# A change to a kernel

A Trainium2 kernel in Tile. Each change is traced through the code before it is run; then its result is given, and at the end why.

## The inputs

From the reference program:

~~~python
D_MODEL = 1024
BATCH = 1
SEQ = 256
DEPTH = 2
N_HEADS = 16
HEAD_DIM = D_MODEL // N_HEADS
MOBA_BLOCK = 256
MOBA_TOPK = 3
Q_CHUNK = 32
ROPE_THETA = 10000.0
RWKV_HEAD = 64
RWKV_HEADS = D_MODEL // RWKV_HEAD
DECAY_LORA = 64
AAA_LORA = 64
GATE_LORA = 128
LNX_EPS = 64e-5
D_FF = ((8 * D_MODEL // 3 + 127) // 128) * 128
CONV_WIDTH = 3
N_MIXERS = 2
N_ATTN_LAYERS = (DEPTH + N_MIXERS - 1) // N_MIXERS
N_RWKV_LAYERS = DEPTH // N_MIXERS
RMS_EPS = 1e-6
kernel_name = 'moba_rwkv7_convffn_hybrid'
_first_inputs = setup_inputs
_narrow_inputs = setup_inputs
~~~

The reference program's inputs, by name, type and shape:

~~~text
x: float32 [1, 256, 1024]
norm_mix: float32 [2, 1024]
norm_ffn: float32 [2, 1024]
norm_final: float32 [1024]
attn_w_qkv: float32 [1, 1024, 3072]
attn_w_o: float32 [1, 1024, 1024]
rwkv_mu: float32 [1, 6, 1024]
rwkv_w_rkv: float32 [1, 3, 1024, 1024]
rwkv_w0: float32 [1, 1024]
rwkv_w1: float32 [1, 1024, 64]
rwkv_w2: float32 [1, 64, 1024]
rwkv_a0: float32 [1, 1024]
rwkv_a1: float32 [1, 1024, 64]
rwkv_a2: float32 [1, 64, 1024]
rwkv_g1: float32 [1, 1024, 128]
rwkv_g2: float32 [1, 128, 1024]
rwkv_k_k: float32 [1, 1024]
rwkv_k_a: float32 [1, 1024]
rwkv_r_k: float32 [1, 16, 64]
rwkv_lnx_w: float32 [1, 1024]
rwkv_lnx_b: float32 [1, 1024]
rwkv_w_o: float32 [1, 1024, 1024]
ffn_w_gate: float32 [2, 1024, 2816]
ffn_w_up: float32 [2, 1024, 2816]
ffn_conv_w: float32 [2, 3, 2816]
ffn_conv_b: float32 [2, 2816]
ffn_w_down: float32 [2, 2816, 1024]
~~~

## The kernel

This version passes the check below. Parts that the changes do not touch are left out, as marked.

~~~python
import math
from contextlib import ExitStack, nullcontext
from itertools import chain
import concourse.bass as bass
import concourse.tile as tile
from concourse import mybir
F32 = mybir.dt.float32
F32R = mybir.dt.float32r
I32 = mybir.dt.int32
AF = mybir.ActivationFunctionType
OP = mybir.AluOpType
AX = mybir.AxisListType.X
S, D, H, N, FF = 256, 1024, 16, 64, 2816
KT, FT, C = D // 128, FF // 128, 128
NB = 15
RMS_EPS, LNX_EPS = 1e-6, 64e-5
DEC = math.exp(-0.5)
NEG = -1e30
VEC = {}
_o = 0
for _n, _w in (("mix0", 8), ("mix1", 8), ("ffn0", 8), ("ffn1", 8), ("final", 8), ("mu", 48), ("w0", 8), ("a0", 8),
               ("k_k", 8), ("k_a", 8), ("r_k", 8), ("lnx_w", 8), ("lnx_b", 8), ("cw0", 66), ("cw1", 66),
               ("cb0", 22), ("cb1", 22)):
    VEC[_n] = _o
    _o += _w
NVEC = _o
CON = {}
_o = 0
for _n, _w in (("ident", 128), ("ones", 128), ("mean", 1), ("head", 128), ("sel", 2),
               ("amask", 384), ("lt", 128), ("le", 128), ("cos", 128), ("sin", 128)):
    CON[_n] = _o
    _o += _w
NCON = _o
class Ring:
    def __init__(self, tl, n, width):
        self.tl, self.n, self.w, self.i = tl, n, width, 0
    def next(self):
        i = self.i % self.n
        self.i += 1
        return self.tl[:, i * self.w:(i + 1) * self.w]
def weave(gens, *others):
    gens, others, live = list(gens), list(others), []
    while gens or live or others:
        if gens:
            live.append(gens.pop(0))
        for group in (live, others):
            for g in list(group):
                try:
                    next(g)
                except StopIteration:
                    group.remove(g)
class Trunk:
    def __init__(self, ctx, tc, a):
        self.tc, self.nc, self.a = tc, tc.nc, a
        nc = self.nc
        pool = lambda n, b, **k: ctx.enter_context(tc.tile_pool(name=n, bufs=b, **k))
        self.cst = pool("cst", 1)
        self.rawp = pool("rawp", 4)
        self.wp = pool("wp", 4)
        self.bp = pool("bp", NB)
        self.wk = pool("wk", 2)
        self.psum = pool("psum", 4, space=bass.MemoryType.PSUM)
        self.h = self.cst.tile([128, KT, S], F32, name="h")
        self.con = self.cst.tile([128, NCON], F32, name="con")
        self.vec = self.cst.tile([128, NVEC], F32, name="vec")
        self.eps = self.cst.tile([128, 3], F32, name="eps")
        nc.vector.memset(self.eps[:, 0:1], RMS_EPS)
        nc.vector.memset(self.eps[:, 1:2], LNX_EPS)
    def table(self, func, after):
        self.nc.scalar.activation(self.eps[:, 2:3], after[:, 0:1], func, scale=0.0)
    def b(self, shape, dt=F32, name="b"):
        return self.bp.tile(shape, dt, name=name, tag="b")
    def acc(self, shape):
        return self.psum.tile(shape, F32, name="acc", tag="acc")
    def pt(self, shape):
        return self.psum.tile(shape, F32, name="pt", tag="pt", bufs=2)
    def pu(self, shape):
        return self.psum.tile(shape, F32, name="pu", tag="pu", bufs=2)
    def t1(self, name="t1"):
        return self.wk.tile([128, S], F32, name=name, tag="t1", bufs=4)
    def t2(self, name="t2"):
        return self.wk.tile([128, 2, S], F32, name=name, tag="t2", bufs=3)
    def v(self, name, i):
        o = VEC[name] + i
        return self.vec[:, o:o + 1]
    def c(self, name, lo=0, n=128):
        o = CON[name] + lo
        return self.con[:, o:o + n]
    def raw(self):
        return self.rawp.tile([128, 1024], F32, name="raw")
    def pieces(self, dram, n, own=0, after=False, fine=0):
        for i in range(n):
            raw = self.raw()
            t = (self.b if i >= n - own else self.wp.tile)([128, 2, 1024], F32R, name="whl")
            w = 512 if i < fine else 1024
            for o in range(0, 1024, w):
                r = raw[:, o:o + w]
                with self.tc.issue_after(self.dma.ins) if after else nullcontext():
                    self.dma = self.nc.sync.dma_start(r, dram[i // 2][:, i % 2 * 1024 + o:i % 2 * 1024 + o + w])
                self.split_act(t[:, 0, o:o + w], t[:, 1, o:o + w], r)
            yield t[:, 0], t[:, 1]
    def split_act(self, hi, lo, src):
        return self.nc.scalar.copy(hi, src), self.nc.vector.tensor_sub(lo, src, hi.bitcast(F32))
    def mm3(self, out, lh, ll, rh, rl, start, stop):
        mm = self.nc.tensor.matmul
        mm(out, lhsT=lh, rhs=rh, start=start, stop=False, skip_group_check=True)
        mm(out, lhsT=lh, rhs=rl, start=False, stop=False, skip_group_check=True)
        mm(out, lhsT=ll, rhs=rh, start=False, stop=stop, skip_group_check=True)
    def begin(self, gname, split=True, tok=False):
        self.g, self.tok = gname, tok
        self.ss = self.wk.tile([128, S], F32, name="ss")
        self.xhi = self.xlo = None
        if split:
            self.xhi = self.b([128, KT, S], F32R, "xhi")
            self.xlo = self.b([128, KT, S], F32R, "xlo")
        self.hg = self.b([128, KT, S], name="hg") if gname == "final" else None
    def finish(self, kt):
# ... lines 118 to 129 left out
        else:
            self.s7 = self.wk.tile([128, S], F32, name="s7", bufs=1)
# ... lines 132 to 134 left out
    def rstd_tok(self):
        nc = self.nc
        ps = self.pt([128, 2])
        part = [self.ss] if self.tok else [self.ss, self.s7]
        for t in range(2):
            for i, z in enumerate(part):
                nc.tensor.matmul(ps[:, t:t + 1], lhsT=z[:, t * 128:t * 128 + 128], rhs=self.c("mean", 0, 1),
                                 start=t == i == 0, stop=i == len(part) - 1, skip_group_check=True)
        r = self.wk.tile([128, 2], F32, name="rtok")
        nc.scalar.activation(r, ps, AF.Sqrt, bias=self.eps[:, 0:1])
        nc.vector.reciprocal(r, r)
        return r
    def rstd(self):
        r = self.rstd_tok()
        ps = self.pt([128, S])
        for t in range(2):
            self.nc.tensor.transpose(ps[:, t * 128:t * 128 + 128], r[:, t:t + 1].to_broadcast([128, 128]),
                                     self.c("ident"))
        return ps
    def out_proj(self, w, gname, split=True):
        nc = self.nc
        ps = []
        late = []
        for kt in range(KT):
# ... lines 159 to 185 left out
        self.first = []
        for lo, n in ((0, 1), (1, 1), (2, 2), (4, 2), (6, 2)):
# ... lines 188 to 193 left out
    def attention(self, nxt="ffn0"):
        nc = self.nc
        xhi, xlo = self.xhi, self.xlo
        V = self.b([128, 2, D], name="V")
# ... lines 198 to 201 left out
        wq, first = self.wq, self.first
        qk = {}
        rt = cs = None
        def unit(g, t):
# ... lines 206 to 217 left out
            if rt is None:
                rt = self.rstd_tok()
                self.table(AF.Exp, rt)
                cs = self.wk.tile([128, 2, 2, 64], F32, name="cs", bufs=1)
# ... lines 222 to 245 left out
                    nc.tensor.transpose(tp[:, j], rot[tt][:, j * 128:j * 128 + 128], self.c("ident"))
                nc.scalar.copy(qk[g][:, t, :, tt * 128:tt * 128 + 128], tp)
        def soft(j):
# ... lines 249 to 258 left out
            st = self.wk.tile([128, 4, 2, 2], F32, name="st", bufs=4)
# ... lines 260 to 275 left out
                    nc.tensor.transpose(tp[:, i], p[:, e, i * 128:i * 128 + 128], self.c("ident"))
                hd = 2 * j + e
                nc.scalar.copy(ptb[hd // 5][:, hd % 5], tp.rearrange("p a b -> p (a b)"))
            if j == H // 2 - 1:
                self.table(AF.Sqrt, p[:, 1])
        def mix(kt):
            po = self.pu([128, S])
            for e in range(2):
                hd, o = 2 * kt + e, slice(64 * e, 64 * e + 64)
                vv = slice(hd * 64, hd * 64 + 64)
                p = ptb[hd // 5][:, hd % 5]
                nc.tensor.matmul(po[o], lhsT=V[:, 0, vv], rhs=p[:, :256], start=True, stop=False,
                                 skip_group_check=True)
                nc.tensor.matmul(po[o, 128:], lhsT=V[:, 1, vv], rhs=p[:, 256:], start=False, stop=True,
                                 skip_group_check=True)
            self.split_act(oh[:, kt], ol[:, kt], po)
            return oh[:, kt], ol[:, kt]
        units = chain.from_iterable(unit(g, t) for g, t in ((1, 0), (1, 1), (0, 2), (1, 2)))
        for _ in chain(unit(0, 0), unit(0, 1)):
            pass
        z = []
        def early():
            for _ in range(13):
                yield
            for kt in range(4):
                z.append(mix(kt))
                yield
        oh = self.b([128, KT, S], F32R, "oh")
        ol = self.b([128, KT, S], F32R, "ol")
        weave(chain.from_iterable((soft(j), iter(())) for j in range(H // 2)), units, early())
        wo = self.out_proj(self.pieces(self.a["wo0"], KT, own=4), nxt)
        next(wo)
        for kt in range(KT):
# ... lines 309 to 311 left out
    def ffn(self, l, nxt, split=True, ahead=iter(())):
        nc = self.nc
        xhi, xlo = self.xhi, self.xlo
        rs = self.wk.tile([128, S], F32, name="rs", bufs=1)
# ... lines 316 to 321 left out
        for f in range(FT):
# ... lines 323 to 332 left out
            nc.scalar.activation(t, g[:, 0, 2:], AF.Identity, scale=cw(2), bias=self.v(f"cb{l}", f))
            nc.vector.scalar_tensor_tensor(t, g[:, 0, 1:S + 1], cw(1), t, op0=OP.mult, op1=OP.add)
            nc.vector.scalar_tensor_tensor(t, g[:, 0, 0:S], cw(0), t, op0=OP.mult, op1=OP.add)
            nc.scalar.activation(t, t, AF.Silu)
            nc.vector.tensor_mul(t, t, g[:, 1, 2:])
            self.split_act(hh[f // 8][0][:, f % 8], hh[f // 8][1][:, f % 8], t)
        self.table(AF.Sqrt, t)
        self.begin(nxt, split)
        w = self.pieces(self.a[f"wd{l}"], FT)
        blk = 0
        for fo in range(KT):
            ps = self.acc([128, S])
            for f in range(FT):
                if blk % 8 == 0:
                    hi, lo = next(w)
                    if blk >= 56 and blk % 16 == 8:
                        next(ahead, None)
                k = slice(blk % 8 * 128, blk % 8 * 128 + 128)
                blk += 1
                self.mm3(ps, hi[:, k], lo[:, k], hh[f // 8][0][:, f % 8], hh[f // 8][1][:, f % 8],
                         f == 0, f == FT - 1)
            nc.vector.tensor_add(self.h[:, fo], self.h[:, fo], ps)
            self.finish(fo)
    def keys_ahead(self):
        for w in self.pieces(self.a["wk"], KT, own=KT, after=True):
            self.ahead.append(w)
            yield
    def rwkv(self, nxt="ffn1"):
        nc, a, tc = self.nc, self.a, self.tc
        mm = nc.tensor.matmul
        ident, sel = self.c("ident"), self.c("sel", 0, 2)
        headr = self.wk.tile([128, 128], F32R, name="headr", bufs=1)
        nc.gpsimd.tensor_copy(headr, self.c("head"))
        wk = self.ahead
        l1 = self.b([128, 2, KT, 128], name="l1")
        nc.sync.dma_start(l1[:, 0], a["w1a1"])
        nc.sync.dma_start(l1[:, 1], a["g1"])
        omk = self.wk.tile([128, KT], F32, name="omk", bufs=1)
        nc.vector.tensor_scalar(omk, self.vec[:, VEC["k_a"]:VEC["k_a"] + KT], -1.0, 1.0, op0=OP.mult, op1=OP.add)
        rs = self.rstd()
        self.table(AF.Sigmoid, rs)
        xn = self.b([128, KT, S + 1], name="xn")
        nc.gpsimd.memset(xn[:, :, 0:1], 0.0)
        xx = self.b([128, KT, S], name="xx")
        def mix(dst, n, kt):
            return nc.vector.scalar_tensor_tensor(dst, xx[:, kt], self.v("mu", n * 8 + kt), xn[:, kt, 1:],
                                                  op0=OP.mult, op1=OP.add)
        def hilo():
            return self.b([128, KT, S], F32R, "mhi"), self.b([128, KT, S], F32R, "mlo")
        def mix2(x, n, kt):
            t = self.t1("mx")
            return mix(t, n, kt), *self.split_act(x[0][:, kt], x[1][:, kt], t)
        xk = hilo()
        pk = []
        pwa, pg = self.pt([128, S]), self.pu([128, S])
        l2 = xv = None
        for kt in range(KT):
            with tc.issue_after(first[0].ins) if kt == 1 else nullcontext():
                nc.vector.scalar_tensor_tensor(xn[:, kt, 1:], self.h[:, kt], self.v("mix1", kt), rs,
                                               op0=OP.mult, op1=OP.mult)
            nc.vector.tensor_sub(xx[:, kt], xn[:, kt, :S], xn[:, kt, 1:])
            first = mix2(xk, 2, kt)
            for fo in range(KT):
                if kt == 0 and fo % 2 == 0:
                    pk.append(self.acc([128, 2, S]))
                f = slice(fo * 128, fo * 128 + 128)
                self.mm3(pk[fo // 2][:, fo % 2], wk[kt][0][:, f], wk[kt][1][:, f], xk[0][:, kt], xk[1][:, kt],
                         kt == 0 and fo % 2 == 0, kt == 7)
            for i, n in enumerate((1, 4)):
                t = self.t1("mx")
                mix(t, n, kt)
                o = slice(64 * i, 64 * i + 64)
                mm(pwa[o], lhsT=l1[:, 0, kt, o], rhs=t, start=kt == 0, stop=kt == 7, skip_group_check=True)
            t = self.t1("mx")
            mix(t, 5, kt)
            mm(pg, lhsT=l1[:, 1, kt], rhs=t, start=kt == 0, stop=kt == 7)
            if kt == 0:
                l2 = self.b([128, 2, D], name="l2")
                nc.sync.dma_start(l2[:, 0], a["w2a2"])
                nc.sync.dma_start(l2[:, 1], a["g2"])
                xv = hilo()
            split = mix2(xv, 3, kt)
            if kt == 3:
                cut = split
        wv = self.pieces(a["wv"], KT)
        with tc.issue_after(cut[1].ins), tc.issue_after(cut[2].ins):
            wv0 = [next(wv) for _ in range(4)]
        lt = self.wk.tile([128, S], F32, name="lt", bufs=1)
        nc.scalar.activation(lt[:64], pwa[:64], AF.Tanh)
        nc.scalar.copy(lt[64:], pwa[64:])
        gt = self.wk.tile([128, S], F32, name="gt", bufs=1)
        nc.scalar.activation(gt, pg, AF.Sigmoid)
        KK = self.b([128, KT, S], name="KK")
        for p in range(4):
            nc.vector.tensor_copy(KK[:, 2 * p:2 * p + 2], pk[p])
        A = self.b([128, KT, S], name="A")
        cm = self.b([128, KT, 2, C + 1], name="cm")
        nc.gpsimd.memset(cm[:, :, :, 0:1], 0.0)
        KE = self.b([128, KT, S], name="KE")
        E2 = self.b([128, KT, 2, C], name="E2")
        E1, E2f = cm, E2.rearrange("p k c t -> p k (c t)")
        mid = self.wk.tile([128, KT, 2], F32, name="mid", bufs=1)
        fac = self.wk.tile([128, KT], F32, name="fac", bufs=1)
        for p in range(4):
            j = slice(2 * p, 2 * p + 2)
            pw, pa = self.pt([128, 2, S]), self.pu([128, 2, S])
            for e in range(2):
                fo = 2 * p + e
                f = slice(fo * 128, fo * 128 + 128)
                mm(pw[:, e], lhsT=l2[:64, 0, f], rhs=lt[:64], start=True, stop=True)
                mm(pa[:, e], lhsT=l2[64:, 0, f], rhs=lt[64:], start=True, stop=True)
            for e in range(2):
                fo = 2 * p + e
                sg = self.t1("sg")
                nc.scalar.activation(sg, pw[:, e], AF.Sigmoid, bias=self.v("w0", fo))
                sig = nc.scalar.activation(A[:, fo], pa[:, e], AF.Sigmoid, bias=self.v("a0", fo))
                for c in range(2):
                    nc.vector.tensor_tensor_scan(cm[:, fo, c, 1:], self.c("ones"), sg[:, c * C:c * C + C], 0.0,
                                                 op0=OP.mult, op1=OP.add)
            t = self.t2("ke")
            for e in range(2):
                fo = 2 * p + e
                nc.vector.tensor_scalar(t[:, e], A[:, fo], self.v("k_a", fo), omk[:, fo:fo + 1],
                                        op0=OP.mult, op1=OP.add)
            nc.vector.tensor_mul(KE[:, j], t, KK[:, j])
            nc.vector.tensor_copy(mid[:, j], cm[:, j, :, C // 2])
            nc.vector.tensor_sub(cm[:, j], cm[:, j], mid[:, j, :, None].to_broadcast([128, 2, 2, C + 1]))
        nc.vector.tensor_add(fac, cm[:, :, 0, C], mid[:, :, 1])
        def prod(dst, mask, x, y, q, new):
            ps = [n([128, 4, 128]) for n in new]
            for i in range(4):
                j, t = 2 * q + i // 2, slice(i % 2 * C, i % 2 * C + C)
                for e in range(2):
                    o = slice(64 * e, 64 * e + 64)
                    mm(ps[e][:, i], lhsT=x[o, j, t], rhs=y[o, j, t], start=True, stop=True)
            for e in range(2):
                if mask is None:
                    nc.scalar.copy(dst[e], ps[e])
                else:
                    m = self.c(mask).bitcast(I32)[:, None, :].to_broadcast([128, 4, 128])
                    nc.vector.copy_predicated(dst[e], m, ps[e])
        def at(k, c):
            return k // 4 * 8 + k % 2 * 4 + k // 2 % 2 * 2 + c
        def four(x, q):
            return [x[q // 2][:, i:i + 4] for i in (q % 2 * 8, q % 2 * 8 + 4)]
        def square(zero=True):
            t = [self.b([128, 16, 128], name="sqr") for _ in range(2)]
            if zero:
                for z in t:
                    nc.gpsimd.memset(z, 0.0)
            return t
        TT = square(False)
        Bh, Kt, Kh = A, KK, KE
        rn = self.wk.tile([128, 2, 16], F32, name="rn", bufs=1)
        def sums(dst, x):
            for e in range(2):
                for tt in range(2):
                    mm(dst[:, tt, 2 * e:2 * e + 2], lhsT=x[:, e, tt * 128:tt * 128 + 128], rhs=sel,
                       start=True, stop=True, skip_group_check=True)
        def spread(ps, r):
            for e in range(4):
                for tt in range(2):
                    mm(ps[e % 2 * 64:e % 2 * 64 + 64, e // 2, tt * 128:tt * 128 + 128],
                       lhsT=r[:, tt, e:e + 1].to_broadcast([128, 64]), rhs=ident, start=True, stop=True,
                       skip_group_check=True)
        pn = self.pt([128, 2, 16])
        for p in range(4):
            t = self.t2("sq")
            for e in range(2):
                fo = 2 * p + e
                nc.scalar.activation(t[:, e], KK[:, fo], AF.Square, scale=self.v("k_k", fo))
            sums(pn[:, :, 4 * p:4 * p + 4], t)
        with tc.issue_after(sig.ins):
            rt = nc.scalar.activation(rn, pn, AF.Sqrt)
        nc.vector.tensor_scalar(rn, rn, 1e-12, None, op0=OP.max)
        nc.vector.reciprocal(rn, rn)
        with tc.issue_after(rt.ins):
            for p in range(4):
                j = slice(2 * p, 2 * p + 2)
                nc.scalar.activation(E2[:, j], cm[:, j, :, 1:], AF.Exp, scale=DEC)
                nc.scalar.activation(cm[:, j], cm[:, j], AF.Exp, scale=-DEC)
            nc.scalar.activation(fac, fac, AF.Exp, scale=-DEC)
            self.table(AF.Sqrt, fac)
        def keys(p):
            j = slice(2 * p, 2 * p + 2)
            ps = self.pu([128, 2, S])
            spread(ps, rn[:, :, 4 * p:4 * p + 4])
            yield
            for e in range(2):
                fo = 2 * p + e
                nc.vector.scalar_tensor_tensor(KK[:, fo], KK[:, fo], self.v("k_k", fo), ps[:, e],
                                               op0=OP.mult, op1=OP.mult)
            nc.vector.tensor_mul(A[:, j], A[:, j], E2f[:, j])
            nc.vector.tensor_mul(A[:, j], A[:, j], KK[:, j])
            kk = KK[:, j].rearrange("p k (c t) -> p k c t", c=2)
            nc.vector.tensor_mul(kk, kk, E1[:, j, :, :C])
            yield
            prod(four(TT, p), None, Bh, Kt, p, (self.pt, self.pu))
        weave(keys(p) for p in range(4))
        G = self.b([128, KT, S], name="G")
        for p in range(4):
            ps = self.pu([128, 2, S])
            for e in range(2):
                fo = 2 * p + e
                mm(ps[:, e], lhsT=l2[:, 1, fo * 128:fo * 128 + 128], rhs=gt, start=True, stop=True)
            nc.scalar.copy(G[:, 2 * p:2 * p + 2], ps)
        VB = self.b([128, 2, D], name="VB")
        V = self.b([128, 2, D], name="V")
        for w in range(2):
            ps = [self.acc([128, 512]) for _ in range(2)]
            for kp in range(4):
                hi, lo = wv0.pop(0) if wv0 else next(wv)
                for k2 in range(2):
                    kt = 2 * kp + k2
                    f = slice(k2 * 512, k2 * 512 + 512)
                    for tt in range(2):
                        x = slice(tt * 128, tt * 128 + 128)
                        self.mm3(ps[tt], xv[0][:, kt, x], xv[1][:, kt, x], hi[:, f], lo[:, f], kt == 0, kt == 7)
            for tt in range(2):
                f = slice(w * 512, w * 512 + 512)
                nc.scalar.copy(VB[:, tt, f], ps[tt])
        xr = self.b([128, KT, S], name="xr")
        for kt in range(KT):
            mix(xr[:, kt], 0, kt)
        GX = self.b([128, 2, 32, 32], name="GX")
        tm = self.wp.tile([128, 2, 1024], F32, name="whl")[:, 0]
        X = GX[:, 1]
# ... lines 560 to 562 left out
        for q in range(4):
            r = slice(32 * q, 32 * q + 32)
            nc.scalar.copy(tg[r, :, :16], TT[0][r, :, r].rearrange("p h t -> p t h"))
            nc.vector.tensor_copy(tg[r, :, 16:], TT[1][r, :, r].rearrange("p h t -> p t h"))
        nc.vector.transpose(GX[:, 0], tg)
        for j in range(31):
            n, m = 31 - j, j + 1
            t = tm[:, :n * m].rearrange("p (a b) -> p a b", b=m)
            nc.vector.tensor_mul(t, GX[:, 0, j + 1:, j:j + 1].to_broadcast([128, n, m]),
                                 X[:, j:j + 1, :m].to_broadcast([128, n, m]))
            last = nc.vector.tensor_sub(X[:, j + 1:, :m], X[:, j + 1:, :m], t)
        Rt = self.b([128, KT, 2, C], name="Rt")
        Rtf = Rt.rearrange("p k c t -> p k (c t)")
        nc.gpsimd.memset(Rt[:, :, :, 0:1], 0.0)
        def state():
            PN = self.b([128, 32, 64], name="PN")
            nc.gpsimd.memset(PN, 0.0)
            DT = square()
# ... lines 581 to 584 left out
            for q in range(4):
                r = slice(32 * q, 32 * q + 32)
                nc.scalar.copy(DT[0][r, :, r].rearrange("p h t -> p t h"), td[r, :, :16])
                nc.vector.tensor_copy(DT[1][r, :, r].rearrange("p h t -> p t h"), td[r, :, 16:])
            def corner32(i):
# ... lines 590 to 627 left out
            V = self.b([128, 2, D], name="V")
            for tt in range(2):
                for w in range(2):
                    f = slice(w * 512, w * 512 + 512)
                    v = VB[:, tt, f].rearrange("p (h v) -> p h v", v=64)
                    m = self.wk.tile([128, 8], F32, name="vm")
# ... lines 634 to 642 left out
            XS = self.b([128, 2, D], name="XS")
            def mv(q):
                m = [mt.next().rearrange("p (a b) -> p a b", a=4) for _ in range(2)]
                prod(m, "lt", Kh, Kt, q, (self.pt, self.pu))
                yield
                ps = self.pt([128, 2, 4, 64])
                for k in range(4):
                    hs = slice((4 * q + k) * 64, (4 * q + k) * 64 + 64)
                    for c in range(2):
                        mm(ps[:, c, k], lhsT=m[k % 2][:, k // 2 * 2 + c], rhs=V[:, c, hs], start=True, stop=True)
                nc.scalar.copy(XS[:, :, 256 * q:256 * q + 256], ps.rearrange("p c e v -> p c (e v)"))
            weave(mv(q) for q in range(4))
            BK = self.b([128, 2, D], name="BK")
# ... lines 656 to 661 left out
            U = XS
            S1 = self.wk.tile([128, 8, 64], F32, name="S1", bufs=1)
            def solve(c, q):
                ps = self.pt([128, 8, 64])
                for k in range(8):
                    hd = 8 * q + k
                    mm(ps[:, k], lhsT=DT[q][:, at(k, c)], rhs=XS[:, c, hd * 64:hd * 64 + 64], start=True, stop=True)
                nc.scalar.mul(U[:, c, q * 512:q * 512 + 512], ps.rearrange("p a b -> p (a b)"), -1.0)
            def chunks(q):
# ... lines 671 to 682 left out
                for k in range(8):
                    o, j = slice(k % 2 * 64, k % 2 * 64 + 64), 4 * q + k // 2
                    mm(ps[k % 2][:, k // 2], lhsT=Kt[o, j, C:], rhs=S1[o, j], start=True, stop=True)
                xs = XS[:, 1, q * 512:q * 512 + 512].rearrange("p (j e v) -> p j e v", e=2, v=64)
                for e in range(2):
                    nc.vector.tensor_add(xs[:, :, e], xs[:, :, e], ps[e])
                yield
                solve(1, q)
            weave(chunks(q) for q in range(2))
            for p in range(4):
                ps = self.acc([128, 2, S])
                for e in range(2):
                    raw = self.raw()
                    nc.sync.dma_start(raw, a["wr"][p][:, e * 1024:e * 1024 + 1024])
                    for kt in range(KT):
                        mm(ps[:, e], lhsT=raw[:, kt * 128:kt * 128 + 128], rhs=xr[:, kt], start=kt == 0, stop=kt == 7)
                nc.scalar.copy(Rtf[:, 2 * p:2 * p + 2], ps)
            for p in range(4):
                j = slice(2 * p, 2 * p + 2)
                nc.vector.tensor_mul(Rt[:, j], Rt[:, j], E1[:, j, :, 1:])
            RK = square()
            for q in range(4):
                prod(four(RK, q), "le", Kh, Rtf, q, (self.acc, self.acc))
            VT = self.b([128, KT, S], name="VT")
            bon = VT
            for p in range(4):
                j = slice(2 * p, 2 * p + 2)
                ps = self.acc([128, 2, S])
                for e in range(2):
                    fo = 2 * p + e
                    for tt in range(2):
                        nc.tensor.transpose(ps[:, e, tt * 128:tt * 128 + 128], VB[:, tt, fo * 128:fo * 128 + 128], ident)
                nc.scalar.copy(VT[:, j], ps)
                t = self.t2("rk")
                for e in range(2):
                    fo = 2 * p + e
                    nc.vector.scalar_tensor_tensor(t[:, e], Rtf[:, fo], self.v("r_k", fo), Kh[:, fo],
                                                   op0=OP.mult, op1=OP.mult)
                th, tl = (self.wk.tile([128, 2, S], F32R, name=n, bufs=1) for n in ("rkh", "rkl"))
                self.split_act(th, tl, t)
                ps = self.acc([128, 2, S])
                mm(ps, lhsT=headr, rhs=th, start=True, stop=False)
                mm(ps, lhsT=headr, rhs=tl, start=False, stop=True)
                nc.vector.tensor_mul(bon[:, j], VT[:, j], ps)
                for fo in (2 * p, 2 * p + 1):
                    nc.vector.scalar_tensor_tensor(bon[:, fo], bon[:, fo], self.v("lnx_b", fo), G[:, fo],
                                                   op0=OP.add, op1=OP.mult)
                    nc.scalar.activation(G[:, fo], G[:, fo], AF.Copy, scale=self.v("lnx_w", fo))
            RB = square()
            for q in range(4):
                prod(four(RB, q), "le", Bh, Rtf, q, (self.acc, self.acc))
            py = [self.acc([128, 2, S]) for _ in range(4)]
            def outs(b):
                for jj in range(2):
                    for c in range(2):
                        for e in range(2):
                            j = 2 * b + jj
                            hd = 2 * j + e
                            yield (j, c, slice(64 * e, 64 * e + 64), slice(hd * 64, hd * 64 + 64), at(hd % 8, c),
                                   py[b][64 * e:64 * e + 64, jj, c * C:c * C + C], jj == c == 0)
            for b in range(4):
                for j, c, o, hs, i, y, first in outs(b):
                    mm(y, lhsT=V[:, c, hs], rhs=RK[b // 2][:, i], start=first, stop=False, skip_group_check=True)
            for b in range(4):
                for j, c, o, hs, i, y, first in outs(b):
                    if c:
                        mm(y, lhsT=S1[o, j], rhs=Rtf[o, j, C:], start=False, stop=False, skip_group_check=True)
            wo = self.out_proj(self.pieces(a["wo1"], KT, own=4), nxt)
            next(wo)
            YC = self.b([128, KT, S], name="YC")
            zh, zl = self.b([128, KT, S], F32R, "zh"), self.b([128, KT, S], F32R, "zl")
            def norm(b):
                for j, c, o, hs, i, y, _ in outs(b):
                    mm(y, lhsT=U[:, c, hs], rhs=RB[b // 2][:, i], start=False, stop=True, skip_group_check=True)
                j = slice(2 * b, 2 * b + 2)
                y = YC[:, j]
# ... lines 759 to 764 left out
                rn = self.wk.tile([128, 2, 4], F32, name="rn4")
# ... lines 766 to 779 left out
    def final(self):
        nc = self.nc
        rs = self.rstd()
        for lo, n in ((0, 2), (2, 2), (4, 2), (6, 1), (7, 1)):
            o = self.hg[:, lo:lo + n]
            nc.vector.tensor_mul(o, o, rs[:, None, :].to_broadcast([128, n, S]))
            nc.sync.dma_start(self.a["out"][:, lo:lo + n], o)
def trunk(tc, a):
    with ExitStack() as ctx:
        t = Trunk(ctx, tc, a)
        t.start()
        t.attention()
        t.ahead = []
        t.ffn(0, "mix1", split=False, ahead=t.keys_ahead())
        t.rwkv()
        t.ffn(1, "final", split=False)
        t.final()
def pack(x, norm_mix, norm_ffn, norm_final, attn_w_qkv, attn_w_o, rwkv_mu, rwkv_w_rkv, rwkv_w0, rwkv_w1, rwkv_w2,
         rwkv_a0, rwkv_a1, rwkv_a2, rwkv_g1, rwkv_g2, rwkv_k_k, rwkv_k_a, rwkv_r_k, rwkv_lnx_w, rwkv_lnx_b,
         rwkv_w_o, ffn_w_gate, ffn_w_up, ffn_conv_w, ffn_conv_b, ffn_w_down):
    import numpy as np
    A = np.asarray
    ca = lambda z: np.ascontiguousarray(z)
    col = lambda z: A(z).reshape(-1, 128).T
    kp = lambda w: A(w).reshape(-1, 128, A(w).shape[-1]).transpose(1, 0, 2)
    out = {"x": ca(A(x)[0].T.reshape(KT, 128, S).transpose(1, 0, 2))}
    def stationary(w):
        n = A(w).shape[1] // 128
        return A(w).reshape(-1, 128, n, 128).transpose(2, 1, 0, 3)
    def stream(w):
        t = stationary(w)
        return ca(t.reshape(-1, 2, 128, 1024).transpose(0, 2, 1, 3).reshape(-1, 128, 2048))
    def moving(w):
        n = A(w).shape[1] // 512
        return ca(A(w).reshape(2, 4, 128, n, 512).transpose(3, 0, 2, 1, 4).reshape(2 * n, 128, 2048))
    wq = moving(A(attn_w_qkv)[0]).reshape(3, 2, 2, 128, 2048)
    out["wqkv"] = ca(np.stack([wq[t, g] for t, g in ((0, 0), (1, 0), (0, 1), (1, 1), (2, 0), (2, 1))])
                     .reshape(12, 128, 2048))
    rows = lambda w: ca(A(w).reshape(4, 2, 128, 1024).transpose(0, 2, 1, 3).reshape(4, 128, 2048))
    out["wo0"], out["wo1"] = rows(A(attn_w_o)[0]), rows(A(rwkv_w_o)[0])
    rkv = A(rwkv_w_rkv)[0]
    out["wr"], out["wk"], out["wv"] = stream(rkv[0]), rows(rkv[1]), moving(rkv[2])
    for l in range(2):
        gu = np.stack([stationary(A(ffn_w_gate)[l]), stationary(A(ffn_w_up)[l])], 2)
        out[f"wgu{l}"] = ca(gu.reshape(FT, 128, 2048))
        d = stationary(A(ffn_w_down)[l]).transpose(1, 0, 2, 3).reshape(128, FT // 2, 2048)
        out[f"wd{l}"] = ca(d.transpose(1, 0, 2))
    out["w1a1"] = ca(np.concatenate([kp(A(rwkv_w1)[0]), kp(A(rwkv_a1)[0])], 2))
    out["g1"] = ca(kp(A(rwkv_g1)[0]))
    out["w2a2"] = ca(np.concatenate([A(rwkv_w2)[0], A(rwkv_a2)[0]], 0))
    out["g2"] = ca(A(rwkv_g2)[0])
    cw = lambda l: A(ffn_conv_w)[l].reshape(3, FT, 128).transpose(2, 1, 0).reshape(128, 66)
    mu = A(rwkv_mu)[0].reshape(48, 128).T
    out["vec"] = ca(np.concatenate(
        [col(A(norm_mix)[0]), col(A(norm_mix)[1]), col(A(norm_ffn)[0]), col(A(norm_ffn)[1]), col(norm_final), mu,
         col(A(rwkv_w0)[0]), col(A(rwkv_a0)[0]), col(A(rwkv_k_k)[0]), col(A(rwkv_k_a)[0]), col(A(rwkv_r_k)[0]),
         col(A(rwkv_lnx_w)[0]), col(A(rwkv_lnx_b)[0]), cw(0), cw(1), col(A(ffn_conv_b)[0]), col(A(ffn_conv_b)[1])], 1))
    f = np.float32
    i = np.arange(128)
    head = (i[:, None] // 64 == i[None] // 64).astype(f)
    ident = np.eye(128, dtype=f)
    sel = (i[:, None] // 64 == np.arange(2)[None]).astype(f)
    causal = np.where(i[None] <= i[:, None], 0.0, NEG).astype(f)
    inv = (1.0 / (10000.0 ** (np.arange(0, 64, 2, dtype=f) / f(64)))).astype(f)
    ang = np.arange(S, dtype=f)[:, None] * inv[None]
    cos, sin = np.cos(ang).astype(f), np.sin(ang).astype(f)
    tk = lambda z: z.reshape(2, 128, 64).transpose(1, 0, 2).reshape(128, 128)
    out["con"] = ca(np.concatenate(
        [ident, np.ones((128, 128), f), np.full((128, 1), 1.0 / D, f), head, sel, causal, np.zeros((128, 128), f), causal, (i[:, None] < i[None]).astype(f),
         (i[:, None] <= i[None]).astype(f), tk(np.concatenate([cos, cos], 1)), tk(np.concatenate([-sin, sin], 1))], 1))
    return out
def kernel(**inputs):
    import numpy as np
    import concourse.bacc as bacc
    from concourse.bass_utils import run_bass_kernel_spmd
    arrays = pack(**inputs)
    nc = bacc.Bacc("TRN2", target_bir_lowering=False, num_devices=1)
    a = {n: nc.dram_tensor(n, z.shape, mybir.dt.from_np(z.dtype), kind="ExternalInput").ap()
         for n, z in arrays.items()}
    a["out"] = nc.dram_tensor("out", (128, KT, S), F32, kind="ExternalOutput").ap()
    with tile.TileContext(nc) as tc:
        trunk(tc, a)
    r = run_bass_kernel_spmd(nc, [arrays], core_ids=[0])
    o = np.asarray(r.results[0]["out"])
    return np.ascontiguousarray(o.transpose(2, 1, 0).reshape(1, S, D))
~~~

## The check

Each version is built for the chip and then run in the instruction-level simulator with its race detector on. The run must end, and the outputs must be finite and agree with the reference within bounds. A version can fail by a data race, a semaphore race, a deadlock, NaN or inf, wrong values, a read of memory that it has not written, or a refusal by the build. The simulator fills memory that was never written with NaN and refuses most reads of bytes that still belong to an earlier tile. Tile gives a tile its slot at its first write; tiles of one tag take their slots in the order in which the code first writes them, while other ready work may be reordered; a deadlock over slots is found when the kernel is built.

## Change 1, to the kernel above

~~~diff
--- before.py
+++ after.py
@@ -367,6 +367,10 @@
         l1 = self.b([128, 2, KT, 128], name="l1")
         nc.sync.dma_start(l1[:, 0], a["w1a1"])
         nc.sync.dma_start(l1[:, 1], a["g1"])
+        l1m = self.b([128, KT, 128], name="l1m")
+        for o, n in ((0, 1), (64, 4)):
+            m = self.vec[:, VEC["mu"] + n * 8:VEC["mu"] + n * 8 + 8, None]
+            nc.vector.tensor_mul(l1m[:, :, o:o + 64], l1[:, 0, :, o:o + 64], m.to_broadcast([128, KT, 64]))
         omk = self.wk.tile([128, KT], F32, name="omk", bufs=1)
         nc.vector.tensor_scalar(omk, self.vec[:, VEC["k_a"]:VEC["k_a"] + KT], -1.0, 1.0, op0=OP.mult, op1=OP.add)
         rs = self.rstd()
@@ -382,82 +386,109 @@
         def mix2(x, n, kt):
             t = self.t1("mx")
             return mix(t, n, kt), *self.split_act(x[0][:, kt], x[1][:, kt], t)
+        pwa, pg = self.pt([128, S]), self.pu([128, S])
+        def lora(kt):
+            nc.vector.scalar_tensor_tensor(xn[:, kt, 1:], self.h[:, kt], self.v("mix1", kt), rs,
+                                           op0=OP.mult, op1=OP.mult)
+            nc.vector.tensor_sub(xx[:, kt], xn[:, kt, :S], xn[:, kt, 1:])
+            mm(pwa, lhsT=l1[:, 0, kt], rhs=xn[:, kt, 1:], start=kt == 0, stop=False)
+            t = self.t1("mx")
+            mix(t, 5, kt)
+            mm(pwa, lhsT=l1m[:, kt], rhs=xx[:, kt], start=False, stop=kt == 7)
+            mm(pg, lhsT=l1[:, 1, kt], rhs=t, start=kt == 0, stop=kt == 7)
         xk = hilo()
         pk = []
-        pwa, pg = self.pt([128, S]), self.pu([128, S])
-        l2 = xv = None
-        for kt in range(KT):
-            with tc.issue_after(first[0].ins) if kt == 1 else nullcontext():
-                nc.vector.scalar_tensor_tensor(xn[:, kt, 1:], self.h[:, kt], self.v("mix1", kt), rs,
-                                               op0=OP.mult, op1=OP.mult)
-            nc.vector.tensor_sub(xx[:, kt], xn[:, kt, :S], xn[:, kt, 1:])
-            first = mix2(xk, 2, kt)
-            for fo in range(KT):
-                if kt == 0 and fo % 2 == 0:
-                    pk.append(self.acc([128, 2, S]))
-                f = slice(fo * 128, fo * 128 + 128)
+        def key(fo, kts):
+            f = slice(fo * 128, fo * 128 + 128)
+            for kt in kts:
                 self.mm3(pk[fo // 2][:, fo % 2], wk[kt][0][:, f], wk[kt][1][:, f], xk[0][:, kt], xk[1][:, kt],
                          kt == 0 and fo % 2 == 0, kt == 7)
-            for i, n in enumerate((1, 4)):
-                t = self.t1("mx")
-                mix(t, n, kt)
-                o = slice(64 * i, 64 * i + 64)
-                mm(pwa[o], lhsT=l1[:, 0, kt, o], rhs=t, start=kt == 0, stop=kt == 7, skip_group_check=True)
-            t = self.t1("mx")
-            mix(t, 5, kt)
-            mm(pg, lhsT=l1[:, 1, kt], rhs=t, start=kt == 0, stop=kt == 7)
-            if kt == 0:
-                l2 = self.b([128, 2, D], name="l2")
-                nc.sync.dma_start(l2[:, 0], a["w2a2"])
-                nc.sync.dma_start(l2[:, 1], a["g2"])
-                xv = hilo()
-            split = mix2(xv, 3, kt)
-            if kt == 3:
-                cut = split
-        wv = self.pieces(a["wv"], KT)
-        with tc.issue_after(cut[1].ins), tc.issue_after(cut[2].ins):
-            wv0 = [next(wv) for _ in range(4)]
-        lt = self.wk.tile([128, S], F32, name="lt", bufs=1)
-        nc.scalar.activation(lt[:64], pwa[:64], AF.Tanh)
-        nc.scalar.copy(lt[64:], pwa[64:])
-        gt = self.wk.tile([128, S], F32, name="gt", bufs=1)
-        nc.scalar.activation(gt, pg, AF.Sigmoid)
         KK = self.b([128, KT, S], name="KK")
-        for p in range(4):
-            nc.vector.tensor_copy(KK[:, 2 * p:2 * p + 2], pk[p])
         A = self.b([128, KT, S], name="A")
         cm = self.b([128, KT, 2, C + 1], name="cm")
         nc.gpsimd.memset(cm[:, :, :, 0:1], 0.0)
         KE = self.b([128, KT, S], name="KE")
         E2 = self.b([128, KT, 2, C], name="E2")
         E1, E2f = cm, E2.rearrange("p k c t -> p k (c t)")
+        Bh, Kt, Kh = A, KK, KE
+        xv = hilo()
+        l2 = self.b([128, 2, D], name="l2")
+        nc.sync.dma_start(l2[:, 0], a["w2a2"])
+        nc.sync.dma_start(l2[:, 1], a["g2"])
+        lt = self.wk.tile([128, S], F32, name="lt", bufs=1)
+        gt = self.wk.tile([128, S], F32, name="gt", bufs=1)
         mid = self.wk.tile([128, KT, 2], F32, name="mid", bufs=1)
         fac = self.wk.tile([128, KT], F32, name="fac", bufs=1)
-        for p in range(4):
-            j = slice(2 * p, 2 * p + 2)
+        two = [slice(2 * p, 2 * p + 2) for p in range(4)]
+        def rates(p):
             pw, pa = self.pt([128, 2, S]), self.pu([128, 2, S])
             for e in range(2):
-                fo = 2 * p + e
-                f = slice(fo * 128, fo * 128 + 128)
+                f = slice((2 * p + e) * 128, (2 * p + e) * 128 + 128)
                 mm(pw[:, e], lhsT=l2[:64, 0, f], rhs=lt[:64], start=True, stop=True)
                 mm(pa[:, e], lhsT=l2[64:, 0, f], rhs=lt[64:], start=True, stop=True)
+            sg = [self.t1("sg") for _ in range(2)]
             for e in range(2):
                 fo = 2 * p + e
-                sg = self.t1("sg")
-                nc.scalar.activation(sg, pw[:, e], AF.Sigmoid, bias=self.v("w0", fo))
-                sig = nc.scalar.activation(A[:, fo], pa[:, e], AF.Sigmoid, bias=self.v("a0", fo))
+                nc.scalar.activation(sg[e], pw[:, e], AF.Sigmoid, bias=self.v("w0", fo))
+                nc.scalar.activation(A[:, fo], pa[:, e], AF.Sigmoid, bias=self.v("a0", fo))
+            return sg
+        def decays(p, sg):
+            j = two[p]
+            for e in range(2):
+                fo = 2 * p + e
                 for c in range(2):
-                    nc.vector.tensor_tensor_scan(cm[:, fo, c, 1:], self.c("ones"), sg[:, c * C:c * C + C], 0.0,
+                    nc.vector.tensor_tensor_scan(cm[:, fo, c, 1:], self.c("ones"), sg[e][:, c * C:c * C + C], 0.0,
                                                  op0=OP.mult, op1=OP.add)
-            t = self.t2("ke")
-            for e in range(2):
-                fo = 2 * p + e
-                nc.vector.tensor_scalar(t[:, e], A[:, fo], self.v("k_a", fo), omk[:, fo:fo + 1],
-                                        op0=OP.mult, op1=OP.add)
-            nc.vector.tensor_mul(KE[:, j], t, KK[:, j])
+                nc.scalar.activation(KE[:, fo], A[:, fo], AF.Identity, scale=self.v("k_a", fo),
+                                     bias=omk[:, fo:fo + 1])
             nc.vector.tensor_copy(mid[:, j], cm[:, j, :, C // 2])
             nc.vector.tensor_sub(cm[:, j], cm[:, j], mid[:, j, :, None].to_broadcast([128, 2, 2, C + 1]))
-        nc.vector.tensor_add(fac, cm[:, :, 0, C], mid[:, :, 1])
+            nc.vector.tensor_add(fac[:, j], cm[:, j, 0, C], mid[:, j, 1])
+        def powers(p):
+            j = two[p]
+            nc.scalar.activation(E2[:, j], cm[:, j, :, 1:], AF.Exp, scale=DEC)
+            nc.scalar.activation(cm[:, j], cm[:, j], AF.Exp, scale=-DEC)
+        def rated(p):
+            nc.vector.tensor_mul(A[:, two[p]], A[:, two[p]], E2f[:, two[p]])
+        def sums(dst, x):
+            for e in range(2):
+                for tt in range(2):
+                    mm(dst[:, tt, 2 * e:2 * e + 2], lhsT=x[:, e, tt * 128:tt * 128 + 128], rhs=sel,
+                       start=True, stop=True, skip_group_check=True)
+        def spread(ps, r):
+            for e in range(4):
+                for tt in range(2):
+                    mm(ps[e % 2 * 64:e % 2 * 64 + 64, e // 2, tt * 128:tt * 128 + 128],
+                       lhsT=r[:, tt, e:e + 1].to_broadcast([128, 64]), rhs=ident, start=True, stop=True,
+                       skip_group_check=True)
+        sqs, rns = {}, {}
+        def square_keys(p):
+            nc.scalar.copy(KK[:, two[p]], pk[p])
+            sqs[p] = self.t2("sq")
+            for e in range(2):
+                fo = 2 * p + e
+                nc.scalar.activation(sqs[p][:, e], KK[:, fo], AF.Square, scale=self.v("k_k", fo))
+        def key_norms(p):
+            pn = self.pt([128, 2, 4])
+            sums(pn, sqs[p])
+            rns[p] = self.wk.tile([128, 2, 4], F32, name="rn")
+            nc.scalar.activation(rns[p], pn, AF.Sqrt)
+        def rates_of_keys(p):
+            nc.vector.tensor_mul(KE[:, two[p]], KE[:, two[p]], KK[:, two[p]])
+        def inverse_norms(p):
+            nc.vector.tensor_scalar(rns[p], rns[p], 1e-12, None, op0=OP.max)
+            nc.vector.reciprocal(rns[p], rns[p])
+        def directions(p):
+            j = two[p]
+            ps = self.pu([128, 2, S])
+            spread(ps, rns[p])
+            for e in range(2):
+                fo = 2 * p + e
+                nc.vector.scalar_tensor_tensor(KK[:, fo], KK[:, fo], self.v("k_k", fo), ps[:, e],
+                                               op0=OP.mult, op1=OP.mult)
+            nc.vector.tensor_mul(A[:, j], A[:, j], KK[:, j])
+            kk = KK[:, j].rearrange("p k (c t) -> p k c t", c=2)
+            nc.vector.tensor_mul(kk, kk, E1[:, j, :, :C])
         def prod(dst, mask, x, y, q, new):
             ps = [n([128, 4, 128]) for n in new]
             for i in range(4):
@@ -482,53 +513,109 @@
                     nc.gpsimd.memset(z, 0.0)
             return t
         TT = square(False)
-        Bh, Kt, Kh = A, KK, KE
-        rn = self.wk.tile([128, 2, 16], F32, name="rn", bufs=1)
-        def sums(dst, x):
-            for e in range(2):
+        VB = self.b([128, 2, D], name="VB")
+        vps = {}
+        def values(i):
+            w, kp = i // 4, i % 4
+            if kp == 0:
+                vps[w] = [self.acc([128, 512]) for _ in range(2)]
+            hi, lo = wvs[i]
+            for k2 in range(2):
+                kt = 2 * kp + k2
+                f = slice(k2 * 512, k2 * 512 + 512)
                 for tt in range(2):
-                    mm(dst[:, tt, 2 * e:2 * e + 2], lhsT=x[:, e, tt * 128:tt * 128 + 128], rhs=sel,
-                       start=True, stop=True, skip_group_check=True)
-        def spread(ps, r):
-            for e in range(4):
+                    x = slice(tt * 128, tt * 128 + 128)
+                    self.mm3(vps[w][tt], xv[0][:, kt, x], xv[1][:, kt, x], hi[:, f], lo[:, f], kt == 0, kt == 7)
+            if kp == 3:
                 for tt in range(2):
-                    mm(ps[e % 2 * 64:e % 2 * 64 + 64, e // 2, tt * 128:tt * 128 + 128],
-                       lhsT=r[:, tt, e:e + 1].to_broadcast([128, 64]), rhs=ident, start=True, stop=True,
-                       skip_group_check=True)
-        pn = self.pt([128, 2, 16])
-        for p in range(4):
-            t = self.t2("sq")
-            for e in range(2):
-                fo = 2 * p + e
-                nc.scalar.activation(t[:, e], KK[:, fo], AF.Square, scale=self.v("k_k", fo))
-            sums(pn[:, :, 4 * p:4 * p + 4], t)
-        with tc.issue_after(sig.ins):
-            rt = nc.scalar.activation(rn, pn, AF.Sqrt)
-        nc.vector.tensor_scalar(rn, rn, 1e-12, None, op0=OP.max)
-        nc.vector.reciprocal(rn, rn)
-        with tc.issue_after(rt.ins):
+                    nc.scalar.copy(VB[:, tt, w * 512:w * 512 + 512], vps[w][tt])
+        def half(kt):
+            if kt == 0:
+                pk.extend(self.acc([128, 2, S]) for _ in range(4))
+            for fo in range(KT):
+                key(fo, (kt,))
+        wv, wvs = self.pieces(a["wv"], KT), []
+        rest = range(4, KT)
+        def order():
+            for kt in range(7):
+                lora(kt)
+            mix2(xk, 2, 0)
+            lora(7)
+            half(0)
+            nc.scalar.activation(lt[:64], pwa[:64], AF.Tanh)
+            nc.scalar.copy(lt[64:], pwa[64:])
+            nc.scalar.activation(gt, pg, AF.Sigmoid)
+            mix2(xk, 2, 1)
+            s0 = rates(0)
+            half(1)
+            mix2(xk, 2, 2)
+            decays(0, s0)
+            s1 = rates(1)
+            half(2)
+            mix2(xk, 2, 3)
+            decays(1, s1)
+            s2 = rates(2)
+            half(3)
+            mix2(xk, 2, 4)
+            mix2(xk, 2, 5)
+            mix2(xk, 2, 6)
+            mix2(xk, 2, 7)
+            decays(2, s2)
+            s3 = rates(3)
+            decays(3, s3)
+            self.table(AF.Exp, A[:, 7])
             for p in range(4):
-                j = slice(2 * p, 2 * p + 2)
-                nc.scalar.activation(E2[:, j], cm[:, j, :, 1:], AF.Exp, scale=DEC)
-                nc.scalar.activation(cm[:, j], cm[:, j], AF.Exp, scale=-DEC)
+                powers(p)
             nc.scalar.activation(fac, fac, AF.Exp, scale=-DEC)
             self.table(AF.Sqrt, fac)
-        def keys(p):
-            j = slice(2 * p, 2 * p + 2)
-            ps = self.pu([128, 2, S])
-            spread(ps, rn[:, :, 4 * p:4 * p + 4])
-            yield
-            for e in range(2):
-                fo = 2 * p + e
-                nc.vector.scalar_tensor_tensor(KK[:, fo], KK[:, fo], self.v("k_k", fo), ps[:, e],
-                                               op0=OP.mult, op1=OP.mult)
-            nc.vector.tensor_mul(A[:, j], A[:, j], E2f[:, j])
-            nc.vector.tensor_mul(A[:, j], A[:, j], KK[:, j])
-            kk = KK[:, j].rearrange("p k (c t) -> p k c t", c=2)
-            nc.vector.tensor_mul(kk, kk, E1[:, j, :, :C])
-            yield
-            prod(four(TT, p), None, Bh, Kt, p, (self.pt, self.pu))
-        weave(keys(p) for p in range(4))
+            for kt in range(4):
+                mix2(xv, 3, kt)
+            wvs.append(next(wv))
+            for p in range(4):
+                rated(p)
+            key(0, rest)
+            key(1, rest)
+            square_keys(0)
+            key(2, rest)
+            mix2(xv, 3, 4)
+            rates_of_keys(0)
+            key_norms(0)
+            mix2(xv, 3, 5)
+            inverse_norms(0)
+            key(3, rest)
+            square_keys(1)
+            directions(0)
+            key(4, rest)
+            rates_of_keys(1)
+            key_norms(1)
+            mix2(xv, 3, 6)
+            inverse_norms(1)
+            prod(four(TT, 0), None, Bh, Kt, 0, (self.pt, self.pu))
+            key(5, rest)
+            square_keys(2)
+            directions(1)
+            key(6, rest)
+            rates_of_keys(2)
+            key_norms(2)
+            mix2(xv, 3, 7)
+            inverse_norms(2)
+            prod(four(TT, 1), None, Bh, Kt, 1, (self.pt, self.pu))
+            key(7, rest)
+            square_keys(3)
+            directions(2)
+            wvs.append(next(wv))
+            values(0)
+            rates_of_keys(3)
+            key_norms(3)
+            inverse_norms(3)
+            prod(four(TT, 2), None, Bh, Kt, 2, (self.pt, self.pu))
+            directions(3)
+            wvs.append(next(wv))
+            values(1)
+            wvs.append(next(wv))
+            prod(four(TT, 3), None, Bh, Kt, 3, (self.pt, self.pu))
+        with tc.manual_schedule(engines={mybir.EngineType.PE, mybir.EngineType.DVE, mybir.EngineType.Activation}):
+            order()
         G = self.b([128, KT, S], name="G")
         for p in range(4):
             ps = self.pu([128, 2, S])
@@ -536,21 +623,10 @@
                 fo = 2 * p + e
                 mm(ps[:, e], lhsT=l2[:, 1, fo * 128:fo * 128 + 128], rhs=gt, start=True, stop=True)
             nc.scalar.copy(G[:, 2 * p:2 * p + 2], ps)
-        VB = self.b([128, 2, D], name="VB")
-        V = self.b([128, 2, D], name="V")
-        for w in range(2):
-            ps = [self.acc([128, 512]) for _ in range(2)]
-            for kp in range(4):
-                hi, lo = wv0.pop(0) if wv0 else next(wv)
-                for k2 in range(2):
-                    kt = 2 * kp + k2
-                    f = slice(k2 * 512, k2 * 512 + 512)
-                    for tt in range(2):
-                        x = slice(tt * 128, tt * 128 + 128)
-                        self.mm3(ps[tt], xv[0][:, kt, x], xv[1][:, kt, x], hi[:, f], lo[:, f], kt == 0, kt == 7)
-            for tt in range(2):
-                f = slice(w * 512, w * 512 + 512)
-                nc.scalar.copy(VB[:, tt, f], ps[tt])
+        for i in range(2, KT):
+            if i > 3:
+                wvs.append(next(wv))
+            values(i)
         xr = self.b([128, KT, S], name="xr")
         for kt in range(KT):
             mix(xr[:, kt], 0, kt)
~~~

### Trace

1. Hunks, in order.
- Hunk 1: new tile `l1m` (tag "b", pool `bp`, `NB = 15`), written by VectorE from `l1[:, 0]` and `mu` columns 1 and 4.
- Hunk 2: `lora(kt)` fills `pwa` (tag "pt") and `pg` (tag "pu"). `key` wraps the `pk` matmuls (tag "acc"). The memset of `cm` and both DMAs of `l2` move ahead of the kt loop. `rates`, `decays`, `powers`, `rated`, `square_keys`, `key_norms`, `directions` split the old loops. `KE` is first written by ScalarE. `rn` becomes one tile per p with 2 slots.
- Hunk 3: `VB` and `values(i)` move up. `order()` issues everything inside `tc.manual_schedule` for PE, DVE and Activation. The `issue_after` edges on `first`, `cut`, `sig`, `rt` go away.
- Hunk 4: the old value loop and the unused `V` go; `values(2..7)` follow `G`.

2. Is the folded LoRA product right? The old operand was `xx * mu + xn` per partition, contracted over partitions with `l1[:, 0, kt, o]`. That equals `l1.T @ xn + (l1 * mu).T @ xx`. `l1m[:, :, 0:64]` uses `n = 1` and `[:, :, 64:128]` uses `n = 4`, as `enumerate((1, 4))` did. `m` is `[128, 8, 1]`, column `n*8 + kt`, broadcast to 64. `pwa` is `[128, 256]` fp32, half a bank. `start=kt == 0` sits on the first of 16 matmuls and `stop=kt == 7` on the last, so there is one group and the values agree.

3. How many "b" slots are held on entry to `rwkv`? `keys_ahead` calls `pieces(..., KT, own=KT)`, so `i >= n - own` holds for every i and each piece is a `self.b` tile. `ffn` runs `blk` over 8 × 22 = 176 blocks. `blk >= 56 and blk % 16 == 8` holds at 56, 72, 88, 104, 120, 136, 152, 168: eight pieces. `begin("mix1", False)` takes no `xhi`, `xlo` or `hg`. Eight slots hold `wk[0..7]`.

Cross-check with the passing version: `wk` 8, `l1` 9, `xn` 10, `xx` 11, `xk` 12 and 13, `l2` 14, `xv[0]` 15, `xv[1]` 16. The sixteenth comes after the `mm3` calls of kt = 0, which are the last readers of `wk[0]`, so a slot is freed without it. The count fits `NB = 15` with nothing to spare.

4. First writes of tag "b" after the change, in code order:
- 1 to 8: `wk[0..7]`
- 9: `l1` (DMA)
- 10: `l1m` (`tensor_mul`)
- 11: `xn` (`memset(xn[:, :, 0:1], 0.0)`)
- 12: `cm` (`memset(cm[:, :, :, 0:1], 0.0)`, now before `order()`)
- 13: `l2` (`dma_start(l2[:, 0], ...)`, now before `order()`)
- 14: `xx` (`tensor_sub` in `lora(0)`)
- 15: `xk[0]` (`scalar.copy` of `split_act` in `mix2(xk, 2, 0)`)
- 16: `xk[1]` (`vector.tensor_sub` of the same `split_act`)

`KK`, `A`, `KE`, `E2`, `xv`, `TT = square(False)` and `VB` are declared earlier but not yet written, so they hold nothing. Write 16 needs one of the first fifteen tiles released.

5. Which of the fifteen can be released before write 16?
- `wk[0..3]`: read in `half(kt)` by `mm3`, whose second matmul reads `xk[1][:, kt]`. That needs write 16.
- `wk[4..7]`: read up to `key(7, rest)`.
- `xn`, `xx`: read up to `mix(xr[:, kt], 0, kt)`.
- `cm`: read as `E1` in `state`.
- `l2`: read by the `G` matmuls after `order()`.
- `xk[0]`: read up to `key(7, rest)`.
- `l1`, `l1m`: last read by the matmuls of `lora(7)`.

Only `l1` and `l1m` are candidates. `order()` reads `for kt in range(7): lora(kt)`, then `mix2(xk, 2, 0)`, then `lora(7)`. The matmuls of `lora(7)` read `xn[:, 7, 1:]`, `xx[:, 7]` and `t`, which VectorE writes inside `lora(7)`, after the `tensor_sub` into `xk[1][:, 0]`. The body of `manual_schedule` is not printed; its use here pins the written order on the three engines named. The Trainium skill, "PSUM — Partial Sum Buffer", states that the VectorE queue is strict FIFO. The cycle is therefore: the write of `xk[1]` waits for a slot; the slot waits for the matmuls of `lora(7)`; these wait for VectorE instructions queued behind the write of `xk[1]`. A deadlock over slots follows.

6. Does the count overflow again if that point were passed? `l1` and `l1m` go after `lora(7)`, and `wk[0..3]` go after `half(0..3)`. Held then: `wk[4..7]` (4), `xn`, `xx`, `cm`, `l2`, `xk` (2), `A`, `KE`: 12. `powers(0)` writes `E2`: 13. `mix2(xv, 3, 0)` writes both `xv`: 15. `square_keys(0)` writes `KK` with `nc.scalar.copy(KK[:, two[p]], pk[p])`: 16. `wk[4..7]` and `xk` are held until `key(7, rest)`. On PE, `key(3, rest)` to `key(7, rest)` stand behind `sums(pn, sqs[0])` of `key_norms(0)`, which needs the Square of `KK`. This is a second cycle of the same kind, again resting on the pinned order.

7. PSUM tags. "pt" has 2 slots, held by `rs` and `pwa`. `rs` is last read in `lora(7)` and `pwa` by the Tanh and copy into `lt`, both ahead of `rates(0)`. "pu": `pg` plus `pa` of `rates(0)` make 2, and `pg` is read before that. "acc": the four `pk` fill it; `values(0)` asks for two after `square_keys(3)`, when all four have been copied out. No cycle arises in PSUM.

8. Accumulation in `pk`. In `half(0)` an even `fo` sets `start`, clearing the bank's bits; the odd `fo` then writes columns 256 to 511 with clear bits and overwrites. Later trips, including `key(fo, rest)` over kt 4 to 7, carry no `start`, so the sums over eight kt are complete when `square_keys(p)` follows `key(2p + 1, rest)`.

9. In-place order. `decays(p)` reads `A` into `KE` before `rated(p)` scales `A`. `rates_of_keys(p)` reads raw `KK` after `square_keys(p)` and before `directions(p)` rewrites it. `fac[:, j]` is taken after the `mid` subtraction and before `powers`. In `powers`, `E2` reads `cm` before the in-place Exp. Each matches the old arithmetic.

10. Small tags. "t1" has 4 slots: two `sg` and one `mx` at most, since `decays(p)` precedes `rates(p + 1)`. `rns[p]` is read by `directions(p)` before `key_norms(p + 1)`. `wp` has 4 slots: `wvs[0..3]`, with `wvs[0]` consumed by `values(0)` well before i = 4 asks for a fifth. The removed `issue_after` edges ordered issue only; data dependencies stay with Tile.

11. Weighing. The arithmetic, the PSUM groups and the small tags close. The "b" count reaches 16 against 15 at the first `mix2(xk, 2, 0)`, and again at `square_keys(0)`. The first is met first and holds on every schedule that keeps the written VectorE order. The remaining doubt is the unprinted `manual_schedule`. The forecast is a deadlock over slots, found when the kernel is built.

Verdict before the run: it deadlocks (chance of passing: 4 in 100).

### Result

The version deadlocked.

~~~text
DeadlockException: Deadlock detected!
Tile raw_4170 (needed by I-4172, InstDMACopy from kernel.py::99) is waiting for a slot of tag 'raw' (without tag= or offset=, a tile's tag is its name) of pool 'rawp' (bufs=4); all of that tag's slots are held by raw_3808, raw_4038, raw_4092, raw_4109.
Tile mlo_3485 (needed by I-3558, InstTensorTensor from kernel.py::103) is waiting for a slot of tag 'b' of pool 'bp' (bufs=15); all of that tag's slots are held by cm_3488, l1_3459, l1m_3462, l2_3494, mhi_3484, whl_2960, whl_3028, whl_3096, whl_3159, whl_3227, whl_3295, whl_3358, whl_3426, xn_3479, xx_3481.
If the tiles on a line above must be live at the same time, raise bufs= for their tag or give some of them another tag.
  line 936, in kernel: with tile.TileContext(nc) as tc:
~~~

## Trying a fix

Step 5 found this: `mlo_3485` is `xk[1]`, and `l1_3459` and `l1m_3462` stand among its 15 holders, awaiting `lora(7)`. Step 6's second cycle also needs curing, and omits `TT[0]`, the 17th tile. So `lora(7)` goes first, and both `xv` tiles follow `key(7, rest)`.

~~~diff
--- before.py
+++ after.py
@@ -538,8 +538,7 @@
         rest = range(4, KT)
         def order():
-            for kt in range(7):
+            for kt in range(KT):
                 lora(kt)
             mix2(xk, 2, 0)
-            lora(7)
             half(0)
             nc.scalar.activation(lt[:64], pwa[:64], AF.Tanh)
@@ -569,6 +568,4 @@
             nc.scalar.activation(fac, fac, AF.Exp, scale=-DEC)
             self.table(AF.Sqrt, fac)
-            for kt in range(4):
-                mix2(xv, 3, kt)
             wvs.append(next(wv))
             for p in range(4):
@@ -578,8 +575,6 @@
             square_keys(0)
             key(2, rest)
-            mix2(xv, 3, 4)
             rates_of_keys(0)
             key_norms(0)
-            mix2(xv, 3, 5)
             inverse_norms(0)
             key(3, rest)
@@ -589,5 +584,4 @@
             rates_of_keys(1)
             key_norms(1)
-            mix2(xv, 3, 6)
             inverse_norms(1)
             prod(four(TT, 0), None, Bh, Kt, 0, (self.pt, self.pu))
@@ -598,5 +592,4 @@
             rates_of_keys(2)
             key_norms(2)
-            mix2(xv, 3, 7)
             inverse_norms(2)
             prod(four(TT, 1), None, Bh, Kt, 1, (self.pt, self.pu))
@@ -604,4 +597,6 @@
             square_keys(3)
             directions(2)
+            for kt in range(KT):
+                mix2(xv, 3, kt)
             wvs.append(next(wv))
             values(0)
~~~

With `l1` and `l1m` released, `xk` makes 14 tiles. After `half(3)` and `powers`, 13 are held; `KK` and `TT[0]` make exactly 15, even if left-out lines keep `E2`. `key(7, rest)` then releases six before `xv` asks for two. `values(0)` still follows all `xv` writes. No tile is added, so space is unchanged. The count has no spare slot, and a fault hidden behind the deadlock remains possible, but a pass is likely. Chance of passing: 85 in 100.

The patched version passed the check.

The run confirms that the deadlock is gone; the patched version was not run on a chip. The patch cures the fault: both waits lose their cycle. It gives up part of the written interleaving: `mix2(xk, 2, 0)` no longer precedes `lora(7)`, and the `xv` mixes no longer sit among the `key` calls. No run tested the two moves apart, so the second rests on the count.

## Why change 1 failed

The rule that decides the case is the checker's: a tile takes its slot at its first write, in code order within its tag, and holds it until its last access. Under `tc.manual_schedule`, whose body is not printed but whose effect the message bears out, with VectorE among the engines named, a stalled VectorE write also holds back every VectorE instruction written after it inside the `with` block, so a slot that the write waits for and that depends on one of those never comes free.

Before the change `xk[1]` was the thirteenth tile of its tag: there was no `l1m`, and `cm` and `l2` were first written later. The kt loop was not pinned either. The `raw` line is likely a consequence: loaded `wv` pieces wait for `split_act` behind the same stall.

The later peak obeys the same rule. `KK` and `TT[0]` are written before `key(7, rest)` lets go of `wk[4..7]` and `xk`, so whatever else is live there has to fit beside them.

On a chip. The build stops while the instructions are being ordered, so no program exists and nothing reaches a chip.

The trace in hindsight. Steps 4 and 5 decided it and hold: the fifteen holders and the waiting tile are those of the message. Step 5 rested on the unprinted `manual_schedule`; the result settles that `lora(7)` was not moved ahead to free `l1`. Step 3 assumed that the left-out lines of `ffn` and `finish` keep no other 'b' tile, which the list of holders confirms. The second overflow of step 6 was never reached. Its count of 16 at `KK`, and the 17 with `TT[0]` that the fix names, hold only if left-out lines read `E2` later: its last printed read is in `rated(3)`, before `square_keys(0)`. If none does, the counts are 15 and 16, so `TT[0]` is still one too many. In the patched version, with both `xv` tiles written later, the count stays within 15 either way. The `raw` wait was not foreseen.

To carry over. When a change adds tiles to a shared tag, moves their first writes earlier or pins the issue order, list the first writes in code order against `bufs`. For the first tile over the count, check whether any holder's last reader can run before that write, and repeat the count through to the peak.
